# A change to a kernel

A Trainium2 kernel in Tile. Each change is traced through the code before it is run; then its result is given, and at the end why.

## The inputs

From the reference program:

~~~python
D_MODEL = 2048
BATCH = 1
SEQ = 256
DEPTH = 1
D_MIX = D_MODEL
D_SSM = D_MIX // 2
D_ATTN = D_MIX - D_SSM
HEAD_DIM = 64
N_HEADS = D_ATTN // HEAD_DIM
SSM_GROUP = 16
N_SSM_GROUPS = D_SSM // SSM_GROUP
SSM_STATE = 64
DILATIONS = ((128, 1), (512, 4), (2048, 16))
D_FF = ((8 * D_MODEL // 3 + 127) // 128) * 128
DT_MIN = 0.001
DT_MAX = 0.1
EPS = 1e-6
NEG_INF = -1e30
_first_inputs = first_inputs
_narrow_inputs = first_inputs
GRID_W = 64
CTX_LEN = 256
NH_A = 8
DK_A = 128
DV_A = 256
QK_A = NH_A * DK_A
V_A = NH_A * DV_A
CONV_W = 3
CHUNK = 64
M_INIT = -1e30
NH_B = 16
NKV_B = 4
HD_B = 128
Q_B = NH_B * HD_B
KV_B = NKV_B * HD_B
ROT_HALF = HD_B // 2
ROPE_THETA = 10000.0
Q_BLOCK = 128
ALPHA = (2 * DEPTH) ** 0.25
BETA = (8 * DEPTH) ** -0.25
KV_WIDTHS = (2 * QK_A, V_A, 4 * NH_A, KV_B, KV_B)
N_KV = 2 * QK_A + V_A + 4 * NH_A + 2 * KV_B
OUT_WIDTHS = (V_A, V_A, Q_B, Q_B, 2 * D_MODEL)
N_IN = N_KV + 2 * V_A + 2 * Q_B + 2 * D_MODEL
_drawn_inputs = setup_inputs
def setup_inputs(seed=0):
    out = dict(first_inputs(seed))
    for name, value in second_inputs(seed + 1).items():
        if name != "x":
            out[name + "_2"] = value
    return out
def setup_inputs(seed=0):
    import zlib
    import numpy as np
    out = dict(_drawn_inputs(seed))
    spreads = {}
    factors = {}
    for name, (base, spread) in spreads.items():
        noise = np.random.default_rng([zlib.crc32(name.encode()), seed]).standard_normal(out[name].shape)
        drawn = base * np.exp(spread * noise) if base else spread * noise
        out[name] = __import__('jax').numpy.asarray(drawn.astype(out[name].dtype))
    for name, factor in factors.items():
        out[name] = (out[name] * factor).astype(out[name].dtype)
    return out
~~~

## The kernel

This version passes the check below. Parts that the changes do not touch are left out, as marked.

~~~python
import math
from itertools import chain
import numpy as np
from concourse import mybir
import concourse.bass as bass
import concourse.tile as tile
F32 = mybir.dt.float32
F32R = mybir.dt.float32r
I32 = mybir.dt.int32
AF = mybir.ActivationFunctionType
OP = mybir.AluOpType
AX = mybir.AxisListType
PSUM = bass.MemoryType.PSUM
DRAM = bass.MemoryType.DRAM
P = 128
D = 2048
T = 256
FF = 5504
EPS = 1e-6
class Nul:
    def __getattr__(self, name):
        return self
    def __call__(self, *a, **k):
        return self
    def __getitem__(self, i):
        return self
    def __enter__(self):
        return self
    def __exit__(self, *a):
        return False
class Parts(tuple):
    pass
class Stream:
# ... lines 34 to 39 stand in the diff
        for key in plan or []:
            if key not in self.off:
                name, k0, nk, n0, w = key
                self.off[key] = at.get(name, 0)
                at[name] = at.get(name, 0) + P * nk * w
        self.units = []
        for p, (name, k0, nk, n0, w) in enumerate(plan or []):
            step = self.step(w)
            for u in range(0, nk, step):
                self.units.append((p, u, min(step, nk - u), w))
        self.asked, self.cur = [], 0
        self.nd = self.nh = self.ns = 0
        self.raw, self.parts = {}, {}
    @staticmethod
    def step(w):
        return 4 if w <= 256 else 2
    def ask(self, key):
        if self.plan is None:
            self.asked.append(key)
        else:
            assert self.plan[len(self.asked)] == key, (key, self.plan[len(self.asked)])
            self.asked.append(key)
    def load(self, upto):
        K = self.K
# ... lines 64 to 70 stand in the diff
            self.raw[self.nd] = r
            self.nd += 1
    def round(self, upto):
        K = self.K
# ... lines 75 to 81 stand in the diff
            K.nc.scalar.activation(hi[:, :nu * w], raw, AF.Copy)
            self.parts[self.nh] = hi, raw, nu * w
            self.nh += 1
    def split(self, upto):
        K = self.K
        while self.ns < min(upto, len(self.units)):
            hi, raw, n = self.parts[self.ns]
            lo = K.wpool.tile([P, 1024], F32R, tag="wlo", name="wlo", bufs=self.LO + 1)
            K.nc.vector.tensor_sub(lo[:, :n], raw, hi[:, :n].bitcast(F32))
            self.parts[self.ns] = hi, lo
            self.ns += 1
    def unit(self):
        if self.plan is None:
            return Nul(), Nul()
        i = self.cur
        self.cur += 1
        self.round(i + 1 + min(self.HI, i + 1))
        self.split(i + 1 + min(self.LO, i + 1))
        return self.parts.pop(i)
class Core:
    def __init__(self, nc, tc, a, plan):
        self.nc, self.tc, self.a = nc, tc, a
        self.dry = plan is None
        self.stream = Stream(self, plan)
        self.now = 0
        self.later = []
        self.side = []
        self.load = 0.0
        self.share = 1350.0
    def pools(self, ctx):
        tp = lambda **k: ctx.enter_context(self.tc.tile_pool(**k))
        self.raw = tp(name="raw", bufs=Stream.RAW)
        self.wpool = tp(name="wpool", bufs=1)
        self.big = tp(name="big", bufs=10)
        self.mid = tp(name="mid", bufs=10)
        self.con = tp(name="con", bufs=1)
        self.sm = tp(name="sm", bufs=4)
        self.accp = tp(name="accp", bufs=2, space=PSUM)
        self.tps = tp(name="tps", bufs=4, space=PSUM)
        self.dram = tp(name="scr", bufs=1, space=DRAM)
    def b8(self, name, shape=(P, 2048), dt=F32):
        return self.big.tile(list(shape), dt, tag="b8", name=name)
    def m4(self, name, shape=(P, 1024), dt=F32):
        return self.mid.tile(list(shape), dt, tag="m4", name=name)
    def t1(self, name, shape=(P, 256), dt=F32):
        return self.sm.tile(list(shape), dt, tag="t1", name=name, bufs=6)
    def t2(self, name, shape=(P, 514), dt=F32):
        return self.sm.tile(list(shape), dt, tag="t2", name=name, bufs=3)
    def s(self, name, shape, dt=F32, bufs=4):
        return self.sm.tile(list(shape), dt, tag=name, name=name, bufs=bufs)
    def c(self, name, shape, dt=F32):
        return self.con.tile(list(shape), dt, tag=name, name=name)
    def ps(self, name="tp", shape=(P, 512)):
        return self.tps.tile(list(shape), F32, tag="tp", name=name)
    def defer(self, ticks, fn):
        self.later.append([self.now + ticks, fn])
    def spawn(self, gen, first=False):
        task = [self.now, gen, False]
        self.side.insert(0 if first else len(self.side), task)
        return task
    def step(self, task):
        try:
            r = next(task[1])
        except StopIteration:
            task[2] = True
            self.side.remove(task)
            return 0.0
        cost, lag = r if isinstance(r, tuple) else (r, 0)
        task[0] = self.now + lag
        return cost
    def tick(self):
        self.now += 1
        due = [l for l in self.later if l[0] <= self.now]
        self.later = [l for l in self.later if l[0] > self.now]
        for _, fn in due:
            fn()
        self.load = max(0.0, self.load - self.share)
        for task in list(self.side):
            while not task[2] and task[0] <= self.now and self.load < self.share:
                self.load += self.step(task)
    def flush(self):
        while self.later:
            l = min(self.later, key=lambda l: l[0])
            self.later.remove(l)
            l[1]()
    def finish(self, *tasks):
        while not all(task[2] for task in tasks):
            self.now += 1
            for task in tasks:
                if not task[2]:
                    self.step(task)
    def gemm(self, form, name, kts, n0, w, xT, evac, early=False):
        nc = self.nc
# ... lines 175 to 181 stand in the diff
                hi, lo = self.stream.unit()
                for j in range(min(step, len(ks) - u0)):
                    xh, xl = xT[ks[u0 + j]]
                    first, last = i == 0, i == nK - 1
                    wh, wl = hi[:, j * w:(j + 1) * w], lo[:, j * w:(j + 1) * w]
                    if form == "B":
                        for t in range(2):
                            ts = slice(t * 128, t * 128 + 128)
                            o = acc[:, t, :w]
                            nc.tensor.matmul(o, xh[:, ts], wh, start=first, stop=False)
                            nc.tensor.matmul(o, xh[:, ts], wl, start=False, stop=False)
                            nc.tensor.matmul(o, xl[:, ts], wh, start=False, stop=last)
                    else:
                        for n in range(w // 128):
                            ns = slice(n * 128, n * 128 + 128)
                            o = acc[:, n // 2, n % 2 * 256:n % 2 * 256 + 256]
                            sk = dict(skip_group_check=True)
                            nc.tensor.matmul(o, wh[:, ns], xh, start=first and n % 2 == 0, stop=False, **sk)
                            nc.tensor.matmul(o, wh[:, ns], xl, start=False, stop=False, **sk)
                            nc.tensor.matmul(o, wl[:, ns], xh, start=False, stop=last, **sk)
                    i += 1
                self.tick()
        evac(acc)
    def gemm_apart(self, name, kts, n0, w, xT, evac, mid, at):
        nc = self.nc
        acc = self.accp.tile([P, 2, 512], F32, tag="acc", name="acc")
        ops = []
        for i in range(0, len(kts), 4):
            ks = kts[i:i + 4]
            self.stream.ask((name, ks[0], len(ks), n0, w))
            for u0 in range(0, len(ks), 4):
                hi, lo = self.stream.unit()
                for j in range(4):
                    ws = slice(j * w, j * w + w)
                    xh, xl = xT[ks[u0 + j]]
                    ops += [(xh, hi[:, ws]), (xh, lo[:, ws]), (xl, hi[:, ws])]
        for t in range(2):
            for i, (x, z) in enumerate(ops):
                if t and i == at:
                    mid()
                nc.tensor.matmul(acc[:, t, :w], x[:, t * 128:t * 128 + 128], z, start=i == 0, stop=i == len(ops) - 1)
            evac(acc, t)
    def new_xT(self, n=16, name="xT"):
        out = {}
        for k0 in range(0, n, 8):
            h = self.b8(name + "h", (P, 8, 256), F32R)
            l = self.b8(name + "l", (P, 8, 256), F32R)
            for k in range(min(8, n - k0)):
                out[k0 + k] = Parts((h[:, k, :], l[:, k, :]))
                out[k0 + k].two = tuple(z[:, k:min(k + 2, 8), :] for z in (h, l))
        return out
    def to_xT(self, src, kts, xT, gain=None):
        nc = self.nc
        for i in range(0, len(kts), 2):
            pair = kts[i:i + 2]
            p = self.ps("tr")
            for j, kt in enumerate(pair):
                for t in range(2):
                    o = j * 256 + t * 128
                    nc.tensor.transpose(p[:, o:o + 128], src(kt, t), self.ident[:])
# ... lines 242 to 270 left out
class Norm:
    def __init__(self, K, name, n):
        self.K, self.name = K, name
        self.ss = K.s(name + "ss", (P, 2, n), bufs=1)
# ... lines 275 to 277 left out
    def mean(self, width):
        K, v = self.K, self.K.nc.vector
        m = K.s(self.name + "ms", (P, 2), bufs=1)
# ... lines 281 to 284 left out
        K, m = self.K, self.mean(width)
        return K.rsqrt(m[:], (P, 2), self.name + "r")
def ffn(K, w, xT, rstd, h, finished, before_last=None):
# ... lines 288 to 293 left out
    def gate_up(b):
        start, width = blocks[b]
        G[b] = K.new_xT(8, "gT")
        for c0, cw in chunks(width):
# ... lines 298 to 307 left out
            K.gemm("B", w + "_w_gate", kx, n0, cw, xT, ev_gate, early=w == "ffn1" and n0 == 0)
            K.gemm("B", w + "_w_up", kx, n0, cw, xT, ev_up)
            ks = [c0 // 128 + k for k in range(cw // 128)]
            def turn(g=g, ks=ks, c0=c0, Gb=G[b]):
                K.to_xT(lambda kt, t: g[:, t, kt * 128 - c0:kt * 128 - c0 + 128], ks, Gb)
            K.defer(2, turn)
    def down(b):
        k0, nk = blocks[b][0] // 128, blocks[b][1] // 128
        for i, (n0, nw) in enumerate(chunks(D)):
# ... lines 317 to 322 left out
            K.gemm("B", w + "_w_down", [k0 + k for k in range(nk)], n0, nw, {k0 + k: G[b][k] for k in range(nk)}, ev)
# ... lines 324 to 338 left out
def exp_exact(K, x, shape, name, out):
    v = K.nc.vector
    n, r, p = (K.s(name + q, shape, bufs=1) for q in "nrp")
    i = K.s(name + "i", shape, I32, bufs=1)
# ... lines 343 to 352 left out
def ssm_prep(K):
# ... lines 354 to 365 left out
    K.mag = K.c("mag", sh)
    K.turn = K.c("turn", sh)
# ... lines 368 to 401 left out
    K.cfold = o
    x, y = K.m4("cx"), K.m4("cy")
    r3 = lambda z: z[:].rearrange("p (j o) -> p j o", j=32)
    b3 = lambda z: z[:, :, None].to_broadcast([P, 32, 32])
    v.tensor_tensor(r3(x), r3(cre), b3(fr), op=OP.mult)
    v.tensor_tensor(r3(y), r3(cim), b3(fi), op=OP.mult)
# ... lines 408 to 410 left out
    v.tensor_tensor(r3(cre), r3(cre), b3(fi), op=OP.mult)
    v.tensor_tensor(r3(cim), r3(cim), b3(fr), op=OP.mult)
# ... lines 413 to 415 left out
    K.steps = K.t1("steps")
    nc.gpsimd.dma_start(K.steps[:], a["steps"])
    K.rot = K.dram.tile([16, P, 1024], F32, name="rot")
# ... lines 419 to 440 left out
    K.cs = K.c("cs", (P, 2, 16))
# ... lines 442 to 445 left out
    K.modT = K.c("modT", (P, 2, 2, 16))
    K.gate = K.dram.tile([1, D], F32, name="gate")
def mod_rows(K, rows, thirds):
    nc, v, a = K.nc, K.nc.vector, K.a
    for third in thirds:
        for half in range(2):
# ... lines 452 to 472 left out
            for row in rows:
                acc = accs[row]
                if third < 2:
                    out = K.modT[:, row, third, half * 8:half * 8 + 8]
                    for q in range(0, 8, 4):
                        p = K.ps("mp", (P, 4, P))
                        for b in range(4):
                            nc.tensor.transpose(p[:, b], acc[:, (q + b) * 128:(q + b) * 128 + 128], K.ident[:])
# ... lines 481 to 492 left out
def layer_stats(K, x, name):
    v = K.nc.vector
    st = K.s(name + "st", (P, 4, 6), bufs=2)
    mv = K.s(name + "mv", (P, 2), bufs=2)
    e = K.s(name + "e", (P, 1), bufs=2)
# ... lines 498 to 504 left out
    K.cnorm = K.dram.tile([2, P, D], F32, name="cnorm")
# ... lines 506 to 514 left out
def token_row(K, r, name):
    nc = K.nc
    p = K.ps("row")
    for t in range(2):
        nc.tensor.transpose(p[:, t * 128:t * 128 + 128], r[:, t:t + 1].to_broadcast([P, P]), K.ident[:])
    row = K.s(name, (P, 256), bufs=1)
    nc.vector.tensor_copy(row[:], p[:, :256])
    return row
class TokenSquares:
    def __init__(self, K, name):
        self.K, self.name = K, name
        self.sum = None
    def add(self, x):
        K = self.K
# ... lines 529 to 534 left out
    def done(self, width):
        K, nc = self.K, self.K.nc
# ... lines 537 to 539 left out
        m = K.s(self.name + "ms", (P, 2), bufs=1)
        nc.vector.tensor_scalar(m[:], p[:, 0:2], 1.0 / width, EPS, op0=OP.mult, op1=OP.add)
        return K.rsqrt(m[:], (P, 2), self.name + "r")
def ssm_states(K, uT):
# ... lines 544 to 568 left out
    for jp in range(16):
# ... lines 570 to 579 left out
        for j in range(2):
            b = bs[j]
            v.tensor_tensor(w[:, :, j], b[:], c[:, j][:, None, :].to_broadcast([P, 2, 256]), op=OP.mult)
            v.tensor_tensor(t[:, :, j], b[:], e[:, j][:, None, :].to_broadcast([P, 2, 256]), op=OP.mult)
# ... lines 584 to 587 left out
        for ri in range(2):
            for j in range(2):
                m = K.mag[:, 2 * jp + j:2 * jp + j + 1].to_broadcast([P, 256])
# ... lines 591 to 618 left out
def attend1(K, qT, kT, vt, mix, sq):
# ... lines 620 to 640 left out
    def turn(kt, e):
# ... lines 642 to 644 left out
        for i in range(3):
            o = slice(i * 128, i * 128 + 128)
            nc.tensor.transpose(p[:, o], S[kt][:, e, o], K.ident[:])
# ... lines 648 to 679 left out
def conv(K, acc, kts, y, scale):
    nc, v = K.nc, K.nc.vector
    for n, kt in enumerate(kts):
# ... lines 683 to 693 left out
def ctx_columns(K, xT):
    nc, v = K.nc, K.nc.vector
    kx = list(range(16))
    K.ck = K.dram.tile([2, P, 1024], F32, name="ck")
    K.cv = K.dram.tile([2, P, 2048], F32, name="cv")
    K.cb = K.dram.tile([2, P, 1056], F32, name="cb")
    tasks = []
    for i in range(2):
        def after(acc, i=i):
# ... lines 703 to 706 left out
            for t in range(2):
                p = K.ps("ckp")
                for n in range(4):
                    nc.tensor.transpose(p[:, n * 128:n * 128 + 128], y[:, n, t * 128:t * 128 + 128], K.ident[:])
# ... lines 711 to 723 left out
    for n0 in range(0, 2048, 512):
        K.gemm("B", "w_in_2", kx, 2048 + n0, 512, xT, keep(K.cv, n0, 512))
    for n0, w in ((0, 288), (288, 256)):
# ... lines 727 to 735 left out
    K.gemm("B", "w_in_2", list(range(16)), 4096 + 544, 512, xT, ev)
def ctx_again(K, xT):
    nc, v = K.nc, K.nc.vector
    for q in range(4):
        x = K.m4("ca", (P, 4, 256))
        nc.sync.dma_start(x[:], K.cuT[:, 4 * q:4 * q + 4, :])
        if q % 2 == 0:
            xT.update({4 * q + k: z for k, z in K.new_xT(8, "cT").items()})
        yield 0, 2
        for k in range(4):
            hi, lo = xT[4 * q + k]
            nc.scalar.activation(hi, x[:, k], AF.Copy)
            v.tensor_sub(lo, x[:, k], hi.bitcast(F32))
        yield 1300
def next_norm(K, h, gain, name, xT, R, spill=None):
    N = Norm(K, name, 4)
    def fin(i):
        c = slice(i * 512, i * 512 + 512)
        for t in range(2):
            N.add(t, i, h[t][:, c])
            if spill is not None:
                K.nc.gpsimd.dma_start(spill[t, :, c], h[t][:, c])
        if i == 0:
            xT.update(K.new_xT())
        src = lambda kt, t: h[t][:, kt * 128:kt * 128 + 128]
        K.defer(2, lambda: K.to_xT(src, [4 * i + q for q in range(4)], xT, gain=gain))
        if i == 3:
            R[name] = N.done(D)
    return fin
def constants(K):
    nc, a = K.nc, K.a
    K.ident = K.c("ident", (P, P))
    nc.sync.dma_start(K.ident[:], a["ident"])
    g = K.c("gains", (P, 3, 16))
    nc.gpsimd.dma_start(g[:], a["gains"])
    K.gain = lambda i: (lambda kt: g[:, i, kt:kt + 1])
def constants1(K):
    nc, a = K.nc, K.a
    yield 0, 6
    for name, shape in (("ones", (P, 1)), ("mask1", (P, 384)), ("halfpi", (P, 1)), ("ssd", (P, 8)), ("glub", (P, 8)),
                        ("gain_ssm", (P, 8)), ("gain_attn", (P, 8)), ("convw", (P, 4, 16))):
        t = K.c(name, shape)
        nc.gpsimd.dma_start(t[:], a[name])
        setattr(K, name, t)
def block1(K):
    nc, v, a = K.nc, K.nc.vector, K.a
    kx = list(range(16))
    h = [K.b8(f"h{t}") for t in range(2)]
    constants(K)
    for n in range(4):
        for t in range(2):
# ... lines 787 to 793 stand in the diff
    if not K.dry:
        K.stream.round(1)
        K.stream.split(1)
    xT = K.new_xT()
    N = Norm(K, "n1", 4)
    src = lambda kt, t: h[t][:, kt * 128:kt * 128 + 128]
    R = {}
    for n in range(4):
        turn = lambda n=n: K.to_xT(src, [4 * n + i for i in range(4)], xT, gain=K.gain(0))
        if n:
            K.defer(2 * n - 1, turn)
        else:
            turn()
        for t in range(2):
            K.defer(2 * n + 1, lambda n=n, t=t: N.add(t, n, h[t][:, n * 512:n * 512 + 512]))
    K.defer(8, lambda: R.update(n1=N.done(D)))
    K.share = 1060.0
    early = [K.spawn(chain(constants1(K), mod_vectors(K), ctx_norm(K), ssm_prep(K), mod_rows(K, (0, 1), (0, 1))))]
    K.hspill = K.dram.tile([2, P, D], F32, name="hspill")
    xT2 = {}
    ffn(K, "ffn1", xT, lambda: R["n1"], h, next_norm(K, h, K.gain(1), "n2", xT2, R, K.hspill))
    K.finish(*early)
    K.share = 1600.0
    r2 = R["n2"]
    K.defer(5, lambda: R.update(rb=token_row(K, r2, "rb")))
    uT, qT, kT = (K.b8(n, (P, 8, 256)) for n in ("uT", "qT", "kT"))
    vt = K.b8("vt", (P, 2, 1024))
    def keepT(dst, i):
        def ev(acc):
            for q in range(2):
                o = dst[:, 4 * i + 2 * q:4 * i + 2 * q + 2, :]
                v.tensor_tensor(o, acc[:, q].rearrange("p (a b) -> p a b", a=2), R["rb"][:, None, :].to_broadcast([P, 2, 256]),
                                op=OP.mult)
        return ev
    for dst, n0 in ((uT, 3072), (qT, 0), (kT, 1024)):
        for i in range(2):
            K.gemm("T", "w_in", kx, n0 + 512 * i, 512, xT2, keepT(dst, i))
        if dst is uT:
            ssm = K.spawn(ssm_states(K, uT))
    cT = {}
    K.cuT = K.dram.tile([P, 16, 256], F32, name="cuT")
    def ctx_load(z):
        x = K.m4("cu", (P, 2, 512))
        for t in range(2):
            nc.gpsimd.dma_start(x[:, t], K.cnorm[t, :, z * 512:z * 512 + 512])
        return x
    def ctx_turn(x, k0):
        p = K.ps("tr")
        for j in range(2):
            for t in range(2):
                o = j * 256 + t * 128
                nc.tensor.transpose(p[:, o:o + 128], x[:, t, (k0 % 4 + j) * 128:(k0 % 4 + j) * 128 + 128], K.ident[:])
# ... lines 846 to 915 left out
    for i, n0 in enumerate(range(0, D, 512)):
# ... lines 917 to 921 left out
def affine(K, p, kt, row, dst):
    hi, lo = dst[kt].two
    x = K.t2("aff", (P, 2, 256))
# ... lines 925 to 932 left out
def log_sigmoid(K, x, sh, out):
    v = K.nc.vector
    y, t, p = (K.s("ls" + q, sh, bufs=1) for q in "ytp")
# ... lines 936 to 948 left out
def gate_rows(K, raw, m0):
    nc, v = K.nc, K.nc.vector
    g = K.s("gg", (P, 2, 32), bufs=1)
    v.tensor_tensor(g[:], raw, K.bif[:, None, :].to_broadcast([P, 2, 32]), op=OP.add)
    g5 = g[:].rearrange("p t (d k h) -> p t d k h", d=2, k=2)
    f, lf = K.s("gf", (P, 2, 2, 8), bufs=1), K.s("glf", (P, 2, 2, 8), bufs=1)
    ig = K.s("gi", (P, 2, 2, 8), bufs=1)
# ... lines 956 to 963 left out
    for src, dst in ((lf, rows[0]), (ig, rows[1])):
        for d in range(2):
            p = K.ps("gp")
            for t in range(2):
                nc.tensor.transpose(p[0:8, t * 128:t * 128 + 128], src[:, t, d, :], K.ident[:])
# ... lines 969 to 972 left out
    one = K.ones[0:8, 0:1].to_broadcast([8, 256])
    for d in range(2):
        x = (lambda z: z[:, 0, :]) if d == 0 else (lambda z: z[:, 1, ::-1])
        v.tensor_tensor_scan(x(b), one, x(rows[0]), 0.0, op0=OP.mult, op1=OP.add)
        v.tensor_sub(a[:, d, :], a[:, d, :], b[:, d, :])
        v.tensor_tensor_scan(x(M), one, x(a), -3e38, op0=OP.mult, op1=OP.max)
        if m0 is not None:
            v.tensor_scalar(M[:, d, :], M[:, d, :], m0[:, d:d + 1], None, op0=OP.max)
    K.gr = b, a, M
    yield 3500
def rows_to_cols(K, rows, name):
    nc = K.nc
    out = K.s(name, (P, 2, 2, 8), bufs=1)
    p = K.ps("rc")
    for t in range(2):
        for d in range(2):
            o = (t * 2 + d) * 8
            nc.tensor.transpose(p[:, o:o + 8], rows[:, d, t * 128:t * 128 + 128], K.ident[0:8, 0:8])
    nc.vector.tensor_copy(out[:].rearrange("p t d h -> p (t d h)"), p[:, :32])
    return out
def ctx_post(K):
    nc, v = K.nc, K.nc.vector
    raw = K.s("craw", (P, 2, 32), bufs=1)
    for t in range(2):
        nc.gpsimd.dma_start(raw[:, t], K.cb[t, :, 0:32])
    yield 0, 2
    yield from gate_rows(K, raw[:], None)
    b, a, M = K.gr
    K.m0 = K.c("m0", (8, 2))
    nx = K.s("cnx", (8, 2), bufs=1)
    w = K.t2("cw", (8, 2, 256))
    for d, end in ((0, 255), (1, 0)):
        v.tensor_add(K.m0[:, d:d + 1], b[:, d, end:end + 1], M[:, d, end:end + 1])
        v.tensor_scalar(nx[:, d:d + 1], M[:, d, end:end + 1], -1.0, None, op0=OP.mult)
        nc.scalar.activation(w[:, d], a[:, d], AF.Exp, bias=nx[:, d:d + 1])
    yield 400, 2
    wT = rows_to_cols(K, w, "cwT")
    K.m0c = K.c("m0c", (P, 2, 8))
    p = K.ps("m0p")
    for d in range(2):
        nc.tensor.matmul(p[:, d * 8:d * 8 + 8], K.m0[:, d:d + 1].to_broadcast([8, P]), K.ident[0:8, 0:8], start=True, stop=True)
    v.tensor_copy(K.m0c[:].rearrange("p d h -> p (d h)"), p[:, :16])
    K.C0 = K.dram.tile([8, P, 2, 257], F32, name="C0")
    for h in range(8):
        if h % 4 == 0:
            k = K.m4("cpk", (P, 2, 512))
            kh, kl = (K.m4(n, (P, 2, 512), F32R) for n in ("cpkh", "cpkl"))
            for t in range(2):
                nc.gpsimd.dma_start(k[:, t], K.ck[t, :, h * 128:h * 128 + 512])
        x = K.m4("cpv", (P, 2, 258))
# ... lines 1023 to 1029 stand in the diff
            v.tensor_sub(kl[:], k[:], kh[:].bitcast(F32))
            yield 1100
        for d in range(2):
            yh, yl = (K.t2(n, (P, 2, 258), F32R) for n in ("cph", "cpl"))
            for t in range(2):
                nc.scalar.activation(yh[:, t], x[:, t], AF.Copy, scale=wT[:, t, d, h:h + 1])
            yield 0, 1
            for t in range(2):
                v.scalar_tensor_tensor(yl[:, t], x[:, t], wT[:, t, d, h:h + 1], yh[:, t].bitcast(F32), op0=OP.mult,
                                       op1=OP.subtract)
            yield 800, 2
            p = K.ps("cp")
            hs = slice(h % 4 * 128, h % 4 * 128 + 128)
            for t in range(2):
                for i, (l, r) in enumerate(((kh, yh), (kh, yl), (kl, yh))):
                    nc.tensor.matmul(p[:, :258], l[:, t, hs], r[:, t], start=t + i == 0, stop=t + i == 3)
            o = K.t2("cpo", (P, 257))
            nc.scalar.activation(o[:], p[:, :257], AF.Copy)
            nc.gpsimd.dma_start(K.C0[h, :, d, :], o[:])
            yield 100
    kb = K.m4("ckb", (P, 2, 512))
    for t in range(2):
        nc.gpsimd.dma_start(kb[:, t], K.cb[t, :, 32:544])
    K.kbT = K.dram.tile([P, 4, 256], F32, name="kbT")
    out = K.m4("ckbT", (P, 4, 256))
    yield 0, 2
    yield from key_norm(K, kb, None, out, 0)
    nc.gpsimd.dma_start(K.kbT[:], out[:])
def head_rms(K, x, name):
    nc, v = K.nc, K.nc.vector
    sq = K.m4("hsq", (P, 2, 512))
    nc.scalar.activation(sq[:], x[:], AF.Square)
    ss = K.s(name + "ss", (P, 8))
    v.tensor_reduce(ss[:], sq[:].rearrange("p t (h e) -> p (t h) e", h=4), axis=AX.X, op=OP.add)
    v.tensor_scalar(ss[:], ss[:], 1.0 / 128, EPS, op0=OP.mult, op1=OP.add)
    return K.rsqrt(ss[:], (P, 8), name)
def rope(K, x, cs, out):
    v = K.nc.vector
    tmp = K.m4("rt", (P, 2, 512))
    for t in range(2):
        b4 = lambda z: z[:, t][:, None, :].to_broadcast([P, 4, 128])
        h4 = lambda z: z[:, t].rearrange("p (h e) -> p h e", h=4)
        v.tensor_tensor(h4(out), h4(x), b4(cs[0]), op=OP.mult)
        y = x[:, t].rearrange("p (h b s e) -> p h b s e", h=4, b=2, s=2)
        z = tmp[:, t].rearrange("p (h b s e) -> p h b s e", h=4, b=2, s=2)
        w = cs[1][:, t].rearrange("p (b s e) -> p b s e", b=2, s=2)
        for s in range(2):
            for b in range(2):
                v.tensor_tensor(z[:, :, b, s], y[:, :, b, 1 - s], w[:, b, s][:, None, :].to_broadcast([P, 4, 32]), op=OP.mult)
    v.tensor_add(out[:], out[:], tmp[:])
def key_norm(K, x, cs, outT, n0):
# ... lines 1081 to 1084 left out
    if cs is None:
        v.tensor_tensor(y[:].rearrange("p t (h e) -> p (t h) e", h=4), x[:].rearrange("p t (h e) -> p (t h) e", h=4),
                        K.knw[:, None, :].to_broadcast([P, 8, 128]), op=OP.mult)
# ... lines 1088 to 1090 left out
    v.tensor_tensor(y3, y3, r[:, :, None].to_broadcast([P, 8, 128]), op=OP.mult)
    yield 3500, 2
    for hp in range(2):
        p = K.ps("kt")
        for j in range(2):
            for t in range(2):
                o = j * 256 + t * 128
                h = 2 * hp + j
                nc.tensor.transpose(p[:, o:o + 128], y[:, t, h * 128:h * 128 + 128], K.ident[:])
        nc.scalar.activation(outT[:, 2 * hp:2 * hp + 2, n0:n0 + 256], p[:].rearrange("p (h t) -> p h t", h=2), AF.Copy)
    yield 0
def query_prep(K, c, x, qT):
# ... lines 1103 to 1105 left out
    r3 = r[:].rearrange("p (t h) -> p t h", t=2)
    v.tensor_scalar(K.qs[:, 0, :, 4 * c:4 * c + 4], r3, s, None, op0=OP.mult)
    v.tensor_scalar(K.qs[:, 1, :, 4 * c:4 * c + 4], r3, -s, None, op0=OP.mult)
# ... lines 1109 to 1112 left out
    for hp in range(2):
        p = K.ps("qt")
        for j in range(2):
            for t in range(2):
                o = j * 256 + t * 128
                h = 2 * hp + j
                nc.tensor.transpose(p[:, o:o + 128], y[:, t, h * 128:h * 128 + 128], K.ident[:])
# ... lines 1120 to 1122 left out
def attend2(K, lane, lanes, qT, kT, va):
    nc, v = K.nc, K.nc.vector
    def parts(x, hi, lo):
        nc.scalar.activation(hi, x, AF.Copy)
        v.tensor_sub(lo, x, hi.bitcast(F32))
    for g in range(lane, 4, lanes):
        O = K.m4("o2", (P, 2, 512))
        kk = K.m4("k2", (P, 2, 512), F32R)
        parts(kT[:, g, :], kk[:, 0], kk[:, 1])
        yield 700
        for hh in range(4):
            h = 4 * g + hh
            Pm = K.m4("P2", (P, 2, 512))
            mx, den = K.s("mx2", (P, 2)), K.s("den2", (P, 2))
            qh, ql = (K.t1(n, (P, 256), F32R) for n in ("q2h", "q2l"))
            parts(qT[h // 8][:, h % 8, :], qh[:], ql[:])
            yield 350, 2
            for t in range(2):
                p = K.ps("s2")
                for i, (l, r) in enumerate(((qh, 0), (qh, 1), (ql, 0))):
                    nc.tensor.matmul(p[:], l[:, t * 128:t * 128 + 128], kk[:, r], start=i == 0, stop=i == 2)
                v.tensor_reduce(mx[:, t:t + 1], p[:], axis=AX.X, op=OP.max)
                v.tensor_mul(mx[:, t:t + 1], mx[:, t:t + 1], K.qs[:, 1, t, h:h + 1])
                nc.scalar.activation(Pm[:, t], p[:], AF.Exp, bias=mx[:, t:t + 1], scale=K.qs[:, 0, t, h:h + 1],
                                     accum_out=den[:, t:t + 1])
                yield 700
            yield 0, 2
            v.reciprocal(den[:], den[:])
            PT = K.m4("PT2", (P, 2, 512))
            for t in range(2):
                p = K.ps("pt2")
                for s in range(4):
                    nc.tensor.transpose(p[:, s * 128:s * 128 + 128], Pm[:, t, s * 128:s * 128 + 128], K.ident[:])
                if t:
                    nc.scalar.activation(PT[:, t], p[:], AF.Copy)
                else:
                    v.tensor_copy(PT[:, t], p[:])
                yield 350
            yield 0, 2
            for t in range(2):
                p = K.ps("o2p")
                for s in range(4):
                    nc.tensor.matmul(p[:, :128], PT[:, t, s * 128:s * 128 + 128], va[:, s, g * 128:g * 128 + 128],
                                     start=s == 0, stop=s == 3)
                v.tensor_scalar(O[:, t, hh * 128:hh * 128 + 128], p[:, :128], den[:, t:t + 1], None, op0=OP.mult)
                yield 250
        for t in range(2):
            nc.gpsimd.dma_start(K.o2[t, :, g * 512:g * 512 + 512], O[:, t])
def mlstm_gates(K, raw):
    nc, v = K.nc, K.nc.vector
    yield from gate_rows(K, raw, K.m0)
    b, a, M = K.gr
    aT = rows_to_cols(K, a, "aT")
# ... lines 1176 to 1187 stand in the diff
    yield 100
def mlstm(K, qT, kT):
    nc, v = K.nc, K.nc.vector
    nM, aT, emT = K.mg
    PARTS = ((0, 0, 256), (256, 128, 128)), ((0, 0, 128), (128, 0, 256))
    def fetch(h):
        if h >= 8:
            return None
        x = K.m4("mvc", (P, 4, 257))
        nc.gpsimd.memset(x[:, 0:2, 256:257], 1.0)
        for t in range(2):
            nc.gpsimd.dma_start(x[:, t, 0:256], K.mv[t, :, h * 256:h * 256 + 256])
        nc.gpsimd.dma_start(x[:, 2:4], K.C0[h])
        return x
# ... lines 1202 to 1210 stand in the diff
            nc.scalar.activation(W[:, d], W[:, d], AF.Exp)
            for s, (o, t0, n) in enumerate(PARTS[d]):
                od = o + 128 * s - t0
                blk = W[:, d, od:od + 128]
                f = 1 - 2 * d
                nc.gpsimd.affine_select(out=blk, in_=blk, pattern=[[f, 128]], base=0, channel_multiplier=-f,
                                        compare_op=OP.is_ge, fill=0.0)
            nc.scalar.activation(qi[:, d], m[:, d], AF.Exp, bias=K.m0c[:, d, h:h + 1])
            v.tensor_mul(qi[:, d], qi[:, d], qT[:, h, :])
            yield 900, 1
        p = K.ps("mS", (P, 2, 256))
        for s in range(2):
            nc.tensor.matmul(p[:, s], kT[:, h, s * 128:s * 128 + 128], qT[:, h, :], start=s == 0, stop=True,
                             skip_group_check=True)
        for d in range(2):
            for s, (o, t0, n) in enumerate(PARTS[d]):
                v.tensor_tensor(W[:, d, o:o + n], W[:, d, o:o + n], p[:, s, t0:t0 + n], op=OP.mult)
        yield 1050
        hold.append((W, qi))
    def rest(h, W, qi, x):
        H = K.t2("mH", (P, 2, 256))
        for d in range(2):
            for t in range(2):
                p = K.ps("mN")
                if d == 0:
                    ls = [(W[:, 0, t * 128:t * 128 + 128], 0)] + ([(W[:, 0, 256:384], 1)] if t else [])
                else:
                    ls = ([(W[:, 1, 0:128], 0)] if t == 0 else []) + [(W[:, 1, 128 + t * 128:256 + t * 128], 1)]
                ls.append((qi[:, d, t * 128:t * 128 + 128], 2 + d))
                for i, (l, r) in enumerate(ls):
                    nc.tensor.matmul(p[:, :257], l, x[:, r], start=i == 0, stop=i == len(ls) - 1)
                dn, da = K.s("mdn", (P, 1)), K.s("mda", (P, 1))
                v.tensor_copy(dn[:], p[:, 256:257])
                v.scalar_tensor_tensor(da[:], dn[:], -1.0, dn[:], op0=OP.mult, op1=OP.max)
                v.tensor_tensor(da[:], da[:], emT[:, t, d, h:h + 1], op=OP.max)
                v.reciprocal(da[:], da[:])
                if d == 0:
                    v.tensor_scalar(H[:, t], p[:, :256], da[:], None, op0=OP.mult)
                else:
                    v.scalar_tensor_tensor(H[:, t], p[:, :256], da[:], H[:, t], op0=OP.mult, op1=OP.add)
                yield 650
        ss = K.s("mss", (P, 2))
        for t in range(2):
            j = K.t1("mj")
            nc.scalar.activation(j[:], H[:, t], AF.Square, accum_out=ss[:, t:t + 1])
        yield 0, 2
        v.tensor_scalar(ss[:], ss[:], 1.0 / 256, EPS, op0=OP.mult, op1=OP.add)
        r = K.rsqrt(ss[:], (P, 2), "mr")
        for t in range(2):
            v.tensor_scalar(H[:, t], H[:, t], r[:, t:t + 1], None, op0=OP.mult)
            nc.gpsimd.dma_start(K.hn[t, :, h * 256:h * 256 + 256], H[:, t])
# ... lines 1262 to 1279 left out
    K.qs = K.c("qs", (P, 2, 2, 16))
def rope_tables(K):
    nc, a = K.nc, K.a
    tab = K.m4("rtab", (P, 4, 2, P))
    K.ropeq, K.ropek = (tab[:, 0], tab[:, 1]), (tab[:, 2], tab[:, 3])
    g = K.t2("rw", (P, 4, P))
# ... lines 1286 to 1292 left out
    for i in range(4):
        nc.vector.tensor_tensor(tab[:, i], tab[:, i], g[:, i][:, None, :].to_broadcast([P, 2, P]), op=OP.mult)
# ... lines 1295 to 1300 left out
def block2(K, h, R):
# ... lines 1302 to 1307 left out
    def normed(q):
        for k0 in (4 * q, 4 * q + 2):
            p = K.ps("tr")
            for j in range(2):
                for t in range(2):
                    o = j * 256 + t * 128
                    nc.tensor.transpose(p[:, o:o + 128], z[q][:, t, (k0 % 4 + j) * 128:(k0 % 4 + j) * 128 + 128], K.ident[:])
# ... lines 1315 to 1341 left out
    for (n0, w), ev in (((0, 288), ev_a), ((288, 256), ev_b), ((544, 512), ev_c)):
# ... lines 1343 to 1349 left out
    K.o2 = K.dram.tile([2, P, D], F32, name="o2")
    K.share = 1500.0
# ... lines 1352 to 1365 left out
    K.mv = K.dram.tile([2, P, D], F32, name="mv")
    for n0 in range(0, D, 512):
# ... lines 1368 to 1375 left out
    K.hn = K.dram.tile([2, P, D], F32, name="hn")
    ml = [K.spawn(mlstm(K, mq, mk))]
    def turned(dst, n0, y, gain=None):
        ks = [n0 // 128 + k for k in range(4)]
        if ks[0] % 8 == 0:
            dst.update({ks[0] + k: x for k, x in K.new_xT(8, "wT").items()})
        K.to_xT(lambda kt, t: y[:, t, kt * 128 - n0:kt * 128 - n0 + 128], ks, dst, gain=gain)
    ybT = {}
    for n0 in range(0, D, 512):
# ... lines 1385 to 1397 left out
    K.mb = K.dram.tile([2, P, D], F32, name="mb")
    for n0 in range(0, D, 512):
# ... lines 1400 to 1410 left out
    for i, n0 in enumerate(range(0, D, 512)):
# ... lines 1412 to 1417 left out
    for n0 in range(0, D, 512):
# ... lines 1419 to 1436 left out
    nc.gpsimd.dma_start(gate[:], K.gate[0:1, :].to_broadcast([P, D]))
    v.tensor_scalar(gate[:], gate[:], 0.25, None, op0=OP.mult)
    mT = {}
    for i, n0 in enumerate(range(0, D, 512)):
# ... lines 1441 to 1456 left out
    nc.gpsimd.dma_start(lnw[:], a["ln_w"].to_broadcast([P, D]))
    nc.gpsimd.dma_start(x5[0:3, :], a["ln_w"].to_broadcast([3, D]))
    nc.gpsimd.dma_start(x5[3:5, :], a["ln_b"].to_broadcast([2, D]))
    m5 = K.s("om5", (5, 2), bufs=1)
    v.tensor_add(m5[:, 0:1], K.ident[0:5, 1:2], K.ident[0:5, 4:5])
# ... lines 1462 to 1467 left out
    co = K.s("oco", (P, 2, 5), bufs=1)
# ... lines 1469 to 1475 left out
            v.bn_stats(st[:, t, b // 256], r[t][:, b:b + 256])
    def weigh(t, n0, w):
        nc.gpsimd.tensor_mul(r[t][:, n0:n0 + w], r[t][:, n0:n0 + w], lnw[:, n0:n0 + w])
    for n0, w in chunks(1536) + [(1536, 256)]:
        def ev(acc):
            for t in range(2):
                ev_part(acc, t, n0, w)
            for t in range(2):
                weigh(t, n0, w)
        K.gemm("B", "w_out_2", kx, n0, w, mT, ev)
    q, L = {}, {}
    def stats(acc, t):
        ev_part(acc, t, 1792, 256)
        weigh(t, 1792, 256)
        mv = K.s("omv", (P, 2), bufs=2)
        e, y = K.s("oe", (P, 1), bufs=2), K.s("oqy", (P, 1), bufs=2)
        i, m = K.s("oqi", (P, 1), I32, bufs=2), K.s("oqt", (P, 1), bufs=2)
        v.bn_aggr(mv[:], st[:, t].rearrange("p a b -> p (a b)"))
        v.tensor_scalar(e[:], mv[:, 1:2], EPS, None, op0=OP.add)
        v.tensor_scalar(i[:], e[:].bitcast(I32), 1, None, op0=OP.logical_shift_right)
        v.tensor_scalar(y[:].bitcast(I32), i[:], -1.0, float(0x5f3759df), op0=OP.mult, op1=OP.add)
        v.tensor_scalar(e[:], e[:], -0.5, None, op0=OP.mult)
        for _ in range(3):
            v.scalar_tensor_tensor(m[:], y[:], e[:], y[:], op0=OP.mult, op1=OP.mult)
            v.scalar_tensor_tensor(y[:], m[:], 1.5, y[:], op0=OP.add, op1=OP.mult)
        q[t] = y
        v.scalar_tensor_tensor(m[:], mv[:, 0:1], -1.0, y[:], op0=OP.mult, op1=OP.mult)
        v.tensor_copy(co[:, t, 0:2].bitcast(F32R), m[:].to_broadcast([P, 2]))
        v.tensor_sub(co[:, t, 2:3], m[:], co[:, t, 0:1])
    def turn(t):
        p = K.ps("co")
        nc.tensor.transpose(p[0:5, :128], co[:, t], K.ident[:])
        L[t] = K.t1("oL", (5, 128), F32R)
        v.tensor_copy(L[t][:], p[0:5, :128])
    K.gemm_apart("w_out_2", kx, 1792, 256, mT, stats, lambda: turn(0), 42)
    zs = [K.m4("oz", (P, 512)) for _ in range(4)]
    for i, z in enumerate(zs):
        nc.scalar.activation(z[:], r[0][:, i * 512:i * 512 + 512], AF.Copy, scale=q[0][:])
    def finish_0(i):
        c = slice(i * 512, i * 512 + 512)
        p = K.ps("fo")
        nc.tensor.matmul(p[:], L[0][:], wb[:, c], start=True, stop=False)
        nc.tensor.matmul(p[:], K.ident[:], zs[i][:], start=False, stop=True)
        nc.scalar.activation(r[0][:, c], p[:], AF.Copy)
        nc.sync.dma_start(a["out"][0:128, c], r[0][:, c])
    for i in range(3):
        finish_0(i)
    turn(1)
    for n0, w in chunks(D):
        c = slice(n0, n0 + w)
        p = K.ps("fo")
# ... lines 1527 to 1534 stand in the diff
    K.x1 = K.dram.tile([2, P, D], F32, name="x1")
    g = [K.m4("gfin") for _ in range(2)]
    for i in range(2):
        nc.gpsimd.dma_start(g[i][:], K.a["g_final"][:, i * 1024:i * 1024 + 1024].to_broadcast([P, 1024]))
    st = K.s("fst", (P, 2, 4, 6), bufs=1)
    def fin(i):
        c = slice(i * 512, i * 512 + 512)
        for t in range(2):
            N.add(t, i, h[t][:, c])
            v.tensor_mul(h[t][:, c], h[t][:, c], g[i // 2][:, i % 2 * 512:i % 2 * 512 + 512])
            v.bn_stats(st[:, t, i], h[t][:, c])
            nc.gpsimd.dma_start(K.x1[t, :, c], h[t][:, c])
        if i == 3:
            ms = N.mean(D)
            e = K.s("fe", (P, 2), bufs=1)
            mvs = K.s("fmv", (P, 2, 2), bufs=1)
            for t in range(2):
                v.bn_aggr(mvs[:, t], st[:, t].rearrange("p a b -> p (a b)"))
            v.scalar_tensor_tensor(e[:], ms[:], EPS, mvs[:, :, 1], op0=OP.mult, op1=OP.add)
            q = K.rsqrt(e[:], (P, 2), "fq")
            R["ms"], R["y"] = ms, h
            R["mr"] = [(mvs[:, t, 0:1], q[:, t:t + 1]) for t in range(2)]
    return fin
def program(K):
    from contextlib import ExitStack
    with ExitStack() as ctx:
        K.pools(ctx)
        ctx.enter_context(K.tc.manual_schedule())
        h, xT3, R = block1(K)
        K.share = 1100.0
        post = K.spawn(chain(ctx_post(K), mod_rows(K, (0,), (2,))))
        constants2(K)
        R["cT"] = {}
        def before_last():
            K.finish(post)
            again.append(K.spawn(ctx_again(K, R["cT"])))
            R["tabs"] = [K.spawn(rope_tables(K))]
        again = []
        R["tabs"] = []
        ffn(K, "ffn2", xT3, lambda: R["n3"], h, last_norm(K, h, R), before_last)
        K.finish(*again)
        block2(K, h, R)
        K.flush()
def cols(g,n): return np.ascontiguousarray(np.asarray(g).reshape(n,128).T)
def pack(plan,W):
    out={}; seen=set()
    for key in plan:
        if key in seen: continue
        seen.add(key); n,k0,nk,n0,w=key
        out.setdefault(n,[]).append(W[n][k0*128:(k0+nk)*128,n0:n0+w].reshape(nk,128,w).transpose(1,0,2).reshape(-1))
    return {"w_"+n:np.concatenate(v) for n,v in out.items()}
def small(I):
    f=np.float32
    a={"x":I["x"][0],"ctx":I["ctx_2"][0]}
    a["ident"]=np.eye(128,dtype=f); a["ones"]=np.ones((128,1),f)
# ... lines 1590 to 1638 left out
def kernel(**inputs):
    import concourse.bacc as bacc
    from concourse.bass_utils import run_bass_kernel_spmd
    I = {k: np.asarray(v) for k, v in inputs.items()}
    dry = Core(Nul(), Nul(), Nul(), None)
    program(dry)
    plan = dry.stream.asked
# ... lines 1646 to 1656 left out
~~~

## The check

Each version is built for the chip and then run in the instruction-level simulator with its race detector on. The run must end, and the outputs must be finite and agree with the reference within bounds. A version can fail by a data race, a semaphore race, a deadlock, NaN or inf, wrong values, a read of memory that it has not written, or a refusal by the build. The simulator fills memory that was never written with NaN and refuses most reads of bytes that still belong to an earlier tile. Tile gives a tile its slot at its first write; tiles of one tag take their slots in the order in which the code first writes them, while other ready work may be reordered; a deadlock over slots is found when the kernel is built. The race detector takes semaphore waits and drains, with what follows from them, as order. Queue order serves between TensorE's matmuls and transposes, except in the row-tile case below; on another engine it does not order a compute instruction's write after an earlier compute instruction's read, whatever the distance. It also counts as data races, when nothing orders them, two engines on one PSUM bank and 32-partition quadrant, reads included; two matmuls from different row tiles of one tiling mode into one bank and quadrant; and two Pool instructions in which different Q7 cores both read or both write the same 16 partitions, the cores being counted from each operand's start partition. A wait on an engine's compute instruction covers its earlier compute instructions. Most reads of SBUF or PSUM bytes last written under another tensor's name are refused, padding included.

## Change 1, to the kernel above

~~~diff
--- before.py
+++ after.py
@@ -34,6 +34,7 @@
     RAW = 3
     HI = 4
     LO = 3
+    EARLY = 7
     def __init__(self, K, plan):
         self.K, self.plan = K, plan
         self.off, at = {}, {}
@@ -64,7 +65,8 @@
         while self.nd < min(upto, len(self.plan)):
             key = self.plan[self.nd]
             name, k0, nk, n0, w = key
-            r = K.raw.tile([P, 2048], F32, tag="raw", name="raw")
+            r = K.m4("raw") if self.nd < self.EARLY else K.raw.tile([P, 2048], F32, tag="raw", name="raw")
+            assert self.nd >= self.EARLY or nk * w <= 1024
             src = K.a["w_" + name]
             ap = bass.AP(tensor=src.tensor, offset=src.offset + self.off[key], ap=[[nk * w, P], [1, nk * w]])
             K.nc.sync.dma_start(r[:, :nk * w], ap)
@@ -75,7 +77,7 @@
         while self.nh < min(upto, len(self.units)):
             p, u, nu, w = self.units[self.nh]
             if u == 0:
-                self.load(p + self.RAW)
+                self.load(max(p + self.RAW, min(p + 6, self.EARLY + self.RAW)))
                 self.raw.pop(p - 2, None)
             raw = self.raw[p][:, u * w:u * w + nu * w]
             hi = K.wpool.tile([P, 1024], F32R, tag="whi", name="whi", bufs=self.HI + 1)
@@ -175,7 +177,7 @@
         acc = self.accp.tile([P, 2, 512], F32, tag="acc", name="acc")
         i, nK = 0, len(kts)
         while i < nK:
-            ks = kts[i:i + (2 if early and i < 4 else 4)]
+            ks = kts[i:i + (2 if early else 4)]
             self.stream.ask((name, ks[0], len(ks), n0, w))
             step = self.stream.step(w)
             for u0 in range(0, len(ks), step):
@@ -787,7 +789,7 @@
             c = slice(n * 512, n * 512 + 512)
             nc.sync.dma_start(h[t][:, c], a["x"][t * 128:t * 128 + 128, c])
         if n < 3 and not K.dry:
-            K.stream.load((2, 3, 3)[n])
+            K.stream.load((2, 4, 6)[n])
     warm = K.s("warm", (P, 1), bufs=1)
     v.memset(warm[:], 0.0)
     nc.scalar.activation(warm[:], warm[:], AF.Copy)
@@ -1023,7 +1025,7 @@
         nc.gpsimd.memset(x[:, :, 256:258], 1.0)
         for t in range(2):
             nc.gpsimd.dma_start(x[:, t, 0:256], K.cv[t, :, h * 256:h * 256 + 256])
-        yield 0, 2
+        yield 0, 4
         if h % 4 == 0:
             nc.scalar.activation(kh[:], k[:], AF.Copy)
             yield 0, 1
@@ -1176,12 +1178,17 @@
     w = K.t2("mrow", (8, 2, 256))
     v.scalar_tensor_tensor(w[:], b, -1.0, M, op0=OP.mult, op1=OP.subtract)
     nc.scalar.activation(w[:], w[:], AF.Exp)
-    nM = K.m4("negM", (8, 2, 512), F32R)
-    r3 = lambda i: nM[:, i].rearrange("p (d t) -> p d t", d=2)
+    nM = K.t2("negM", (40, 512), F32R)
+    zero = K.s("zero40", (40, 1), bufs=1)
+    nc.gpsimd.memset(zero[:], 0.0)
+    v.tensor_copy(nM[:], zero[:].to_broadcast([40, 512]))
+    r3 = lambda i: nM[32 * i:32 * i + 8].rearrange("p (d t) -> p d t", d=2)
     v.tensor_scalar(r3(0), M, -1.0, None, op0=OP.mult)
     v.scalar_tensor_tensor(r3(1), M, -1.0, r3(0).bitcast(F32), op0=OP.mult, op1=OP.subtract)
-    K.pick = K.c("pick", (8, 8), F32R)
-    v.tensor_copy(K.pick[:], K.ident[0:8, 0:8])
+    K.pick = K.c("pick", (40, 8), F32R)
+    v.tensor_copy(K.pick[:], zero[:].to_broadcast([40, 8]))
+    for i in range(2):
+        v.tensor_copy(K.pick[32 * i:32 * i + 8], K.ident[0:8, 0:8])
     yield 1900, 3
     emT = rows_to_cols(K, w, "emT")
     K.mg = nM, aT, emT
@@ -1202,9 +1209,8 @@
     def scores(h):
         W, qi = K.m4("mW", (P, 2, 384)), K.t2("mqi", (P, 2, 256))
         m = K.ps("mM", (P, 2, 256))
-        sel = K.pick[:, h:h + 1].to_broadcast([8, P])
-        for i in range(2):
-            nc.tensor.matmul(m[:].rearrange("p d t -> p (d t)"), sel, nM[:, i], start=i == 0, stop=i == 1)
+        sel = K.pick[:, h:h + 1].to_broadcast([40, P])
+        nc.tensor.matmul(m[:].rearrange("p d t -> p (d t)"), sel, nM[:], start=True, stop=True)
         for d in range(2):
             for s, (o, t0, n) in enumerate(PARTS[d]):
                 v.tensor_scalar(W[:, d, o:o + n], m[:, d, t0:t0 + n], aT[:, s, d, h:h + 1], 0.0, op0=OP.add, op1=OP.min)
@@ -1527,8 +1533,7 @@
         nc.tensor.matmul(p[:], L[1][:], wb[:, c], start=True, stop=True)
         v.scalar_tensor_tensor(r[1][:, c], r[1][:, c], q[1][:], p[:], op0=OP.mult, op1=OP.add)
         nc.sync.dma_start(a["out"][128:256, c], r[1][:, c])
-        if n0 == 512:
-            finish_0(3)
+    finish_0(3)
 def last_norm(K, h, R):
     nc, v = K.nc, K.nc.vector
     N = Norm(K, "n4", 4)
~~~

### Trace

1. The hunks in order.
 - `EARLY = 7` is a new constant.
 - In `load`, the first seven raw loads use `K.m4("raw")` (tag m4, 10 slots of 4 KiB) instead of the raw pool (3 slots of 8 KiB).
 - In `round`, the lookahead becomes `max(p + RAW, min(p + 6, EARLY + RAW))`.
 - In `gemm`, an early call asks for two k-tiles per key all the way through.
 - In `block1`, the preloads become (2, 4, 6).
 - In `ctx_post`, the lag goes from 2 to 4.
 - In `mlstm_gates`, `negM` moves from tag m4 to tag t2 with shape (40, 512). `zero40` is new and `pick` becomes (40, 8).
 - In `scores`, one matmul with 40 contraction rows replaces two with 8.
 - `finish_0(3)` moves after the last loop.

2. Do the early raw tiles fit? `early` holds for the ffn1 gate at n0 = 0. With 16 k-tiles and two per key, that gives keys 0 to 7. Width 384 gives 2 * 384 = 768, which the new assert permits for nd 0 to 6. The transfer writes `r[:, :nk * w]`, and the unit reads exactly `u * w` to `u * w + nu * w` of it. `pack` builds from the same plan, so offsets agree with the shorter keys.

3. The loads by hand:
 - p = 0 gives max(3, min(6, 10)) = 6, so nd 0 to 5 are loaded.
 - p = 1 gives 7, so nd 6, the last m4 load.
 - p = 2, 3 and 4 give 8, 9 and 10, so nd 7, 8 and 9 take the three raw-pool slots.
 - p = 5 to 7 stay at 10.
 - p = 8 gives 11, so nd 10 waits for the readers of nd 7.

 Those readers are the ScalarE copy and the VectorE subtraction of unit 7. The load is issued from SP, and neither reader depends on nd 10, so no cycle arises.

4. Can the seven m4 raw tiles block the side tasks? After `unit()` for i = 0, the split has reached min(3, 1) + 1 = 2 units. After i = 1 it has reached 4, after i = 2 it is 6, and after i = 3 it is 7. So all seven tiles have their last reader by tick 4. `constants1` opens the early chain with `yield 0, 6`, so m4 requests from that chain come later. Three further m4 slots remain before any reuse. This place closes on those counts.

5. The 40-row operand. `zero` is fully written by a GpSimd memset. `nM[:]` and `K.pick[:]` are then written over all 40 partitions by VectorE copies, so no unwritten row is read. `r3(i)` then covers rows 0 to 7 and 32 to 39, so both starts lie on quadrant boundaries. For `r3(1)`, both inputs start at partition 0 and only the output starts at 32. The Trainium skill's rule on two VectorE SBUF inputs concerns inputs that start in different quadrants, so it is not triggered.

6. Values: column h of `pick` is 1 at rows h and 32 + h. The product is therefore hi of -M plus its remainder, the same sum that two matmuls accumulated before. Rows 8 to 31 give 0 * 0. One matmul with `start=True, stop=True` writes 512 fp32 columns, one full bank. The Trainium skill's PSUM page states that limit, and it is met exactly. Values and accumulation close.

7. Slots of tag t2: `t2` is declared with `bufs=3`, and 514 fp32 columns cover 512, so the size fits. Lifetime is the next question. `K.mg = nM, aT, emT` carries `nM` into `mlstm`, where every `scores(h)` reads `nM[:]`. Its last reader is `scores(7)`. One of three slots is therefore held from `mlstm_gates` through nearly the whole of `mlstm`. Before the change, `nM` held one of ten m4 slots.

8. Who else takes t2 there? `mrow` is read by `rows_to_cols(K, w, "emT")` and is then free. In each head, `scores` writes `K.t2("mqi", ...)` and `rest` writes `K.t2("mH", ...)`. `mqi` of head h is read in `rest(h)` by the matmul on `qi[:, d, ...]` for d = 0 and d = 1. `mH` is first written at d = 0, t = 0, before the d = 1 matmuls. So `mqi` and `mH` of one head overlap. With `nM` that makes three, the full count.

9. Is the next head's `mqi` written before `rest(h)` ends? The driver loop is left out. The printed lines show `scores` and `rest` as separate generators, a queue `hold.append((W, qi))` between them, and `fetch` returning None for `h >= 8`, so fetching runs ahead of the heads.

 If heads run strictly in turn, the order is `nM`, `mqi0`, `mH0`, `mqi1`. `mqi1` takes `mqi0`'s slot after the d = 1 matmuls, and three slots suffice.

 If `scores(1)` precedes or interleaves with `rest(0)`, the order is `nM`, `mqi0`, `mqi1`, `mH0`. `mH0` then needs a slot:
 - `nM` waits for `scores(7)`.
 - `mqi1` waits for `rest(1)`.
 - `mqi0` waits for the d = 1 matmuls of `rest(0)`, which need slots of tag `tp` (`bufs=4`); the d = 0 `mN` tiles hold two of them until VectorE readers that stand at or behind the first write of `mH0`, and with the other two taken as well the d = 1 matmuls cannot run.

 That would be a cycle. The earlier code needed exactly three slots under that order, which matches `bufs=3`. The deciding lines are not printed. The hand-over list makes the overlapping order somewhat more likely, but does not prove it.

10. The remaining places. `yield 0, 4` only delays a step, and `finish` steps tasks regardless of lag. `finish_0(3)` reads `zs[3]`, `L[0]` and `wb`, all written before the loop, and writes out rows 0 to 127 at column 1536 on, which no other line in the tail touches. Its last two instructions copy into `r[0][:, c]` and then send it, a dependence that Tile tracks.

11. Weighing: loads, values, partition starts and the tail all close. The one exposed place is `nM` held in a three-slot tag beside `mqi` and `mH`. Under the overlapped driver that `hold` suggests, the build would find the first `mH` without a slot on every schedule. Under a serial driver the count is exactly three and the version runs. The forecast leans towards a deadlock over t2 slots, with real doubt because the driver is not visible.

Verdict before the run: it deadlocks (chance of passing: 45 in 100).

### Result

The version deadlocked.

~~~text
DeadlockException: Deadlock detected!
Tile raw_21374 (needed by I-21375, InstDMACopy from kernel.py::72) is waiting for a slot of tag 'raw' (without tag= or offset=, a tile's tag is its name) of pool 'raw' (bufs=3); all of that tag's slots are held by raw_21188, raw_21237, raw_21315.
Tile mH_21363 (needed by I-21373, InstTensorScalarPtr from kernel.py::1254) is waiting for a slot of tag 't2' of pool 'sm' (bufs=3); all of that tag's slots are held by mqi_21065, mqi_21296, negM_19045.
Tile mN_21417 (needed by I-21418, InstMatmult from kernel.py::1247) is waiting for a slot of tag 'tp' of pool 'tps' (bufs=4); all of that tag's slots are held by mN_21364, mN_21406, tr_21392, tr_21399.
If the tiles on a line above must be live at the same time, raise bufs= for their tag or give some of them another tag.
  line 1658, in kernel: with tile.TileContext(nc) as tc:
~~~

## Trying a fix

Step 9 found this fault in its overlapping order. `mH_21363` is its `mH0`, waiting for tag `t2` of pool `sm` (bufs=3); `mqi_21065` and `mqi_21296` are the two `mqi` tiles, and `negM_19045` is the third holder. The repair tried here takes `negM` out of t2.

~~~diff
--- before.py
+++ after.py
@@ -1179,5 +1179,5 @@
     v.scalar_tensor_tensor(w[:], b, -1.0, M, op0=OP.mult, op1=OP.subtract)
     nc.scalar.activation(w[:], w[:], AF.Exp)
-    nM = K.t2("negM", (40, 512), F32R)
+    nM = K.m4("negM", (40, 512), F32R)
     zero = K.s("zero40", (40, 1), bufs=1)
     nc.gpsimd.memset(zero[:], 0.0)
~~~

The t2 tag returns to its earlier load of `mqi` and `mH`, three slots for an order that needs exactly three. `negM` again holds one of ten m4 slots for the same lifetime as before the change, and its 2 KiB fit the 4 KiB slot, so the space total does not grow. The 40-row operand and its single matmul stay. What remains open is the simulator run, which the deadlock hid: early m4 loads, longer lag, 40-row values. Chance of passing: 88 in 100.

The patched version passed the check.

The run confirms that the build completes and the check passes with `nM` in tag m4, though the patched version was not run on a chip. The patch cures the fault. It gives up only the move of `negM` out of m4, so one of ten slots is again held through `mlstm`; the 40-row single matmul stays. No hunk was tested alone. That the blocked tile is head 0's `mH` is likely, since the driver loop is left out.

## Why change 1 failed

The rule, from the code and the message: tiles of one tag that must be live at once may not exceed its `bufs`, and a tile read by every `scores(h)` counts against its tag until the last head. Before the change `K.m4("negM", ...)` kept this long-lived tile among ten slots, which left all three t2 slots to the tiles of the heads.

On a chip. The build stops while the instructions are being ordered, so no program exists and nothing reaches a chip.

The trace in hindsight. Steps 7 to 9 decided it: they counted `negM`, two `mqi` and `mH` against three slots. The overlapping order was left open because the driver loop is not printed; the message settles it. Step 9's "matches `bufs=3`" for the earlier code is consistent with the patched version, which passes with three t2 slots and `negM` elsewhere.

The counts in steps 3 and 4 hold: the lookahead gives 6, 7, 8, 9 and 10 for p = 0 to 4, stays at 10 up to p = 7 and is 11 at p = 8, and `i + 1 + min(3, i + 1)` gives 2, 4, 6 and 7 for i = 0 to 3.

To carry over. When a tile that lives across a whole loop is moved to a tag with few slots, count it together with every tile of that tag that overlapping iterations keep live, and compare with `bufs`.
